# A change to a kernel

A Trainium2 kernel in raw Bass. Each change is traced through the code before it is run; then its result is given, and at the end why.

## The inputs

From the reference program:

~~~python
D_MODEL = 1024
BATCH = 1
SEQ = 256
DEPTH = 1
PLE_DIM = 256
D_POOL = 512
POOL_WINDOWS = (2, 4, 8, 16)
N_POOL_GROUPS = len(POOL_WINDOWS)
POOL_GROUP = D_POOL // N_POOL_GROUPS
D_ATTN = D_MODEL - D_POOL
N_HEADS = 8
HEAD_DIM = D_ATTN // N_HEADS
MOBA_BLOCK = 256
MOBA_TOPK = 3
Q_CHUNK = 32
NUM_BUCKETS = 32
MAX_DISTANCE = 128
D_FF = 2816
CONV_WIDTH = 3
EPS = 1e-6
D_IN = D_POOL + 3 * D_ATTN
DEPTH_2 = 2
N_MEM = 256
N_MIXERS = 3
HEAD_DIM_2 = 64
MIX_HEADS = 12
MIX_WIDTH = MIX_HEADS * HEAD_DIM_2
XA_HEADS = 4
XA_WIDTH = XA_HEADS * HEAD_DIM_2
OUT_IN = MIX_WIDTH + XA_WIDTH
ROPE_THETA = 500000.0
ROT_DIM = HEAD_DIM_2 // 4
LN_EPS = 1e-5
RMS_EPS = 1e-6
DEEPNORM_ALPHA = (2.0 * DEPTH_2) ** 0.25
DEEPNORM_BETA = (8.0 * DEPTH_2) ** -0.25
NSA_KV_HEADS = 4
NSA_GROUP = MIX_HEADS // NSA_KV_HEADS
NSA_KV_WIDTH = NSA_KV_HEADS * HEAD_DIM_2
CMP_LEN = 32
CMP_STRIDE = 16
CMP_HIDDEN = 128
SEL_BLOCK = 64
SEL_TOPK = 16
WINDOW = 512
NSA_QBLOCK = 32
MLA_Q_RANK = 256
def setup_inputs(seed=0):
    out = dict(first_inputs(seed))
    for name, value in second_inputs(seed + 1).items():
        if name != "x":
            out[name + "_2"] = value
    return out
def setup_inputs(seed=0):
    import zlib
    import numpy as np
    out = dict(_drawn_inputs(seed))
    spreads = {}
    factors = {'conv_b': 3.584,
     'nsa_cmp_pe_2': 6.227,
     'mla_q_norm_2': 8.0,
     'mla_kv_norm_2': 8.0,
     'moe_b_grp_2': 6.314,
     'moe_b_exp_2': 8.0}
    for name, (base, spread) in spreads.items():
        noise = np.random.default_rng([zlib.crc32(name.encode()), seed]).standard_normal(out[name].shape)
        drawn = base * np.exp(spread * noise) if base else spread * noise
        out[name] = __import__('jax').numpy.asarray(drawn.astype(out[name].dtype))
    for name, factor in factors.items():
        out[name] = (out[name] * factor).astype(out[name].dtype)
    return out
~~~

## The kernel

This version passes the check below. Parts that the changes do not touch are left out, as marked.

~~~python
from contextlib import ExitStack
import numpy as np
import concourse.bass as bass
from concourse import mybir
F32 = mybir.dt.float32
F32R = mybir.dt.float32r
I32 = mybir.dt.int32
ALU = mybir.AluOpType
ACT = mybir.ActivationFunctionType
AX = mybir.AxisListType
T, D = 256, 1024
KC = 8
BIG = 1.0e30
# ... lines 14 to 17 left out
NCMP = 15
# ... lines 19 to 28 left out
def constants():
# ... lines 30 to 46 left out
    inv = np.concatenate([
# ... lines 48 to 52 left out
    cok = (end[None, :] <= t[:, None]).astype(np.float32).reshape(2, 128, NCMP).transpose(1, 0, 2)
# ... lines 54 to 61 left out
C_ID, C_MASK, C_COK, C_INV, C_CNT, C_RANK, C_FLIP, C_UP, C_ONE, C_IOTA = 0, 128, 384, 414, 438, 502, 506, 634, 762, 890
# ... lines 63 to 68 left out
class Banks:
# ... lines 70 to 72 left out
    def plan(self, stage, n, banks, own=True):
# ... lines 74 to 79 left out
    def work(self, stage, n, own=True):
        self.plan(stage, n, [(self.turn + i) % 4 for i in range(4)], own)
        self.turn = (self.turn + n) % 4
    def ap(self, stage, i):
        return self.psum[self.at[stage, i][0]]
# ... lines 85 to 102 left out
class Own:
    def __init__(self, sem):
        self.sem, self.n = sem, 0
    def step(self, ins):
        self.n += 1
        ins.then_inc(self.sem, 1)
# ... lines 109 to 114 left out
def build(nc, ins, out, const, onehot, scratch):
    ctx = ExitStack()
    with ctx:
        def sb(name, shape, dt=F32):
            return ctx.enter_context(nc.sbuf_tensor(name, shape, dt))
        def sem(name):
            return ctx.enter_context(nc.semaphore(name))
        s_cst, s_mem, s_xin, s_early, s_small, s_bias, s_p, s_out = (
            sem(f"s_{n}") for n in ("cst", "mem", "xin", "early", "small", "bias", "p", "out"))
# ... lines 124 to 134 left out
        s_relx, s_angle, s_trig = (
            sem(f"s_{n}") for n in ("relx", "angle", "trig"))
# ... lines 137 to 148 left out
        B = Banks(psum, [sem(f"s_full{i}") for i in range(8)], [sem(f"s_evac{i}") for i in range(8)])
# ... lines 150 to 157 left out
        with ExitStack() as same:
            hTr, yTr = (same.enter_context(nc.sbuf_tensor(n, [128, KC, T], F32R)) for n in ("hTr", "yTr"))
# ... lines 160 to 163 left out
        colv = sb("colv", [128, 112])
# ... lines 165 to 177 left out
        mv = sb("mv", [128, 2, 2, T])
        wge = sb("wge", [128, 2, KC, 20])
        bge = sb("bge", [128, 2, 20])
        w2c = sb("w2c", [128, 2, 64])
        ident = cst[:, C_ID:C_ID + 128]
        mask = cst[:, C_MASK:C_MASK + 256]
        cok = cst[:, C_COK:C_COK + 30].rearrange("p (t n) -> p t n", t=2)
        inv = cst[:, C_INV:C_INV + 24]
# ... lines 186 to 195 left out
        PSC, QN, KN, CW, CB, NROWS = 16, 20, 22, 23, 89, 111
        mem = ar(2 * D).rearrange("p (t d) -> p t d", t=2)
        memT = ar(KC * T).rearrange("p (c t) -> p c t", c=KC)
        qk1 = ar(8 * T).rearrange("p (g t) -> p g t", g=8)
        qT, kT = qk1[:, 0:4, :], qk1[:, 4:8, :]
        rows = ar(128)
        relx = ar(8)
        oh = ar(384)
        rb = ar(384)
        pes = ar(128)
        btab = ar(8 * 256).rearrange("p (h s) -> p h s", h=8)
        wpool = ar(4 * 128).rearrange("p (g d) -> p g d", g=4)
# ... lines 208 to 250 left out
        posi = sm(3).bitcast(I32)
# ... lines 252 to 257 left out
        ang = sm(72).rearrange("p (k n) -> p k n", k=3)
        trig = sm(144).rearrange("p (q k n) -> p q k n", q=2, k=3)
        kk_ = sm(72).rearrange("p (k n) -> p k n", k=3)
        posf = sm(3)
        peT = sm(32)
        cbias = sm(30).rearrange("p (t n) -> p t n", t=2)
# ... lines 264 to 285 left out
        def cols(w, kc, n0, n):
            return (lambda a: a[:, 0:kc * n].rearrange("p (c n) -> p c n", c=kc),
                    w[:, n0:n0 + n].rearrange("(c p) n -> p c n", p=128))
        w_in, w_up, w_down, w_n = ins["w_in"][0], ins["w_up"][0], ins["w_down"][0], ins["nsa_w_in_2"][0]
        w_m, w_kv, w_o2 = ins["mla_w_in_2"][0], ins["mem_w_kv_2"], ins["w_out_2"]
        units, piece, name_of = [], [], {}
        def unit(name, parts, m=0, n=0):
            u = len(units)
            name_of[name] = u
            before = units[u - 3]["parts_so_far"] if u >= 3 else 0
            units.append(dict(parts=parts, parts_so_far=before + len(parts), pieces=(len(piece), len(piece) + n)))
            for j in range(n):
# ... lines 298 to 311 stand in the diff
                            for gv in range(2)], 1024, 4)
        for u in range(6):
            n = min(4, NJ - 4 * u)
            unit(f"dn{u}", [(lambda a, n=n: a[:, 0:n * 1024].rearrange("p (c n) -> p c n", c=n),
                             w_down[u * 512:u * 512 + n * 128, :].rearrange("(c p) n -> p c n", p=128))], 1024, n)
        unit("ple", [(lambda a: a[:, 0:2048].rearrange("p (c n) -> p c n", c=2),
                      ins["w_ple"][0].rearrange("(c p) n -> p c n", p=128))])
        for c in range(2):
            by_cols(f"pg{c}", ins["w_ple_gate"][0], c * 512, 512)
# ... lines 321 to 323 left out
        unit("cmp", [(lambda a, kv=kv: a[:, kv * 2048:kv * 2048 + 2048].rearrange("p (c h) -> p c h", c=16),
                      ins["nsa_cmp_w1_2"][0, kv].rearrange("(c p) h -> p c h", p=128)) for kv in range(2)])
# ... lines 326 to 329 left out
        unit("uq", [(lambda a: a[:, 0:2304].rearrange("p (c n) -> p c n", c=2),
                     ins["mla_w_uq_2"][0].rearrange("(c p) n -> p c n", p=128))])
        unit("ukv", [(lambda a: a[:, 0:1536], ins["mla_w_ukv_2"][0])])
# ... lines 333 to 338 left out
        def first_piece(name):
            return units[name_of[name]]["pieces"][0]
        def used(p, c):
            return s_pc, 2 * p + 1 + c
        def expert_unit(i, k):
            kind, ex = ORDER[k]
            w = ins[{"g": "moe_w_gate_2", "u": "moe_w_up_2", "d": "moe_w_down_2"}[kind]][i, ex]
# ... lines 346 to 348 left out
        def half_loaded(i, k, h):
            n = sum(1 for j in range(48) if j % 5 == k % 5)
# ... lines 351 to 359 stand in the diff
        def attention_tiles(a, jobs, pairs):
            settled[a] = list(B.drains)
            B.plan(f"t{a}", jobs, [3, 4, 5])
            B.plan(f"o{a}", pairs, [6, 7], own=False)
# ... lines 364 to 370 stand in the diff
        B.plan("dn", 4, [4, 5, 6, 7], own=False)
        B.work("ple", 4)
        B.work("x2", 4)
        B.work("pg", 4, own=False)
        B.work("x3", 4)
        B.work("n", 12, own=False)
        B.work("kc", 6)
        for kv in range(2):
            B.work(f"ch{kv}", 1)
            B.work(f"cc{kv}", 1)
        for stage, n in (("qt", 3), ("kt", 1), ("cs", 2), ("ks", 3), ("kw", 3), ("xq", 1), ("pt", 6)):
            B.work(stage, n)
        attention_tiles(1, 32, 8)
        B.work("oa", 4, own=False)
        def moe_tiles(i):
            for t in range(2):
                B.work(f"xr{i}{t}", 2)
                B.work(f"lg{i}{t}", 1)
            B.work(f"lt{i}", 1)
            B.work(f"ct{i}", 1)
# ... lines 391 to 393 left out
        B.work("x4", 4)
        B.work("m", 4, own=False)
        for stage, n in (("xq2", 1), ("cq", 1), ("ck", 1)):
            B.work(stage, n)
        for n in range(6):
            B.work(f"mp{n}", 2)
            if n >= 2:
                B.work(f"mt{n - 2}", 2)
        for n in (4, 5):
            B.work(f"mt{n}", 2)
        attention_tiles(2, 32, 8)
        B.work("ob", 4, own=False)
# ... lines 406 to 422 left out
        def nsa(h, t):
            mk, w = msk(t)
            r, c, kv = 64 * (h % 2), h // 2, h // 3
            q = qT2[r:r + 64, c, t * 128:t * 128 + 128]
            return dict(
                S=[(q, ksT[r:r + 64, kv + 1 - h % 2, 0:w], w, mk, sgt[:, t, 3 * h + 1:3 * h + 2]),
                   (q, kwT[r:r + 64, kv + 1 - h % 2, 0:w], w, mk, sgt[:, t, 3 * h + 2:3 * h + 3])],
                v=[[pj[:, s, 1536 + kv * 64:1536 + kv * 64 + 64] for s in range(2)],
                   [pj[:, s, 2048 + kv * 64:2048 + kv * 64 + 64] for s in range(2)]],
                extra=[(kcm[1][0:NCMP, kv, :], PcT[h][0:NCMP, t * 128:t * 128 + 128])])
        def mla(h, t):
            mk, w = msk(t)
            return dict(S=[(qT3[0:96, h, t * 128:t * 128 + 128], kT3[0:96, h, 0:w], w, mk, None)],
                        v=[[vm[:, s, h, :] for s in range(2)]])
        def cross(i, xq):
            def make(h, t):
                r, c = 64 * (h % 2), h // 2
                return dict(S=[(xq[r:r + 64, c, t * 128:t * 128 + 128], mkT[r:r + 64, i, c, :], 256, None, None)],
                            v=[[mv[:, i, s, h * 64:h * 64 + 64] for s in range(2)]])
# ... lines 442 to 459 left out
        for ex in range(16):
# ... lines 461 to 465 left out
            elif ex % 2 == 0:
# ... lines 467 to 471 left out
        def sync_program(e):
            stage_of = {"mk0": ("mk0", 0), "mv0": ("mv0", 1), "mk1": ("mk1", 0), "mv1": ("mv1", 1), "ple": ("ple", 3),
# ... lines 474 to 479 left out
            def load(name, wait=True):
                u = name_of[name]
                if wait and u >= 3:
# ... lines 483 to 492 stand in the diff
                src = ins[name]
                if name == "conv_w":
# ... lines 495 to 497 left out
                e.dma_start(rows[at:at + view, :], src).then_inc(s_early, 16)
                at += view
            e.dma_start(relx[0:32, :], ins["rel_bias"]).then_inc(s_early, 16)
            e.dma_start(oh[0:33, :], onehot).then_inc(s_early, 16)
            for k in range(2):
                e.dma_start(pes[16 * k:16 * k + 16, :],
                            ins["nsa_cmp_pe_2"][0, k].rearrange("(c q) d -> c (q d)", q=2)).then_inc(s_early, 16)
            pcol = ins["positions_2"].rearrange("a t -> t a")
# ... lines 506 to 512 stand in the diff
            e.dma_start(pin, ins["p"][0, 0].rearrange("(t p) d -> p t d", p=128)).then_inc(s_p, 16)
            for name in names[names.index("up1"):names.index("oa1") + 1]:
                load(name)
# ... lines 516 to 518 left out
            def expert_loads(i, held, after):
# ... lines 520 to 529 left out
                with e.If(n <= CAP):
                    for k in range(5, 48):
                        kind, ex = ORDER[k - 5]
                        for h in range(2):
# ... lines 534 to 536 left out
                            elif c <= 4:
# ... lines 538 to 541 left out
                    if after:
                        e.wait_ge(s["dn"], 30)
                        load(after[0], False)
                        e.wait_ge(s["mcut"], 124)
                        load(after[1], False)
                        e.wait_ge(s["dn"], 32)
                        load(after[2], False)
                with e.Else():
# ... lines 550 to 558 left out
                    if after:
                        e.wait_ge(s["dn"], 16)
                        for name in after:
                            load(name, False)
            expert_loads(0, ("oa0", "cmp", "oa1"), ("m0", "m1", "ob0"))
            for name in ("uq", "ukv", "ob1"):
                load(name)
# ... lines 566 to 570 left out
        def tensor_program(e):
# ... lines 572 to 576 left out
            def await_empty(*stages):
                for stage in stages:
                    for sem_, n in B.all_empty(stage):
                        e.wait_ge(sem_, n)
            def turn_row(stage, i0, t, src):
                for c in range(2):
                    bk = claim(stage, i0 + c)
                    for q in range(4):
                        kc = 4 * c + q
                        ins_ = e.transpose(bk[:, q * 128:q * 128 + 128], src[:, t, kc * 128:kc * 128 + 128], ident)
                    ins_.then_inc(B.sem_full(stage, i0 + c))
# ... lines 588 to 595 left out
            def mem_k(i):
                e.wait_ge(*loaded(f"mk{i}"))
                wv = slot_of(f"mk{i}")[:, 0:KC * 256].rearrange("p (c n) -> p c n", c=KC)
                bk = claim(f"mk{i}", 0)
                for q in range(2):
                    for k in range(KC):
                        ins_ = e.matmul(bk[:, q * 256:q * 256 + 256], wv[:, k, q * 128:q * 128 + 128], memT[:, k, :],
                                        start=(k == 0), stop=(k == KC - 1))
                ins_.then_inc(B.sem_full(f"mk{i}", 0))
            def mem_v(i):
                e.wait_ge(*loaded(f"mv{i}"))
                wv = slot_of(f"mv{i}")[:, 0:KC * 256].rearrange("p (c n) -> p c n", c=KC)
                for t in range(2):
                    bk = claim(f"mv{i}", t)
                    for k in range(KC):
                        ins_ = e.matmul(bk[:, 0:256], memT[:, k, t * 128:t * 128 + 128], wv[:, k, :],
                                        start=(k == 0), stop=(k == KC - 1))
                    ins_.then_inc(B.sem_full(f"mv{i}", t))
# ... lines 614 to 629 left out
            def feat3(stage, i0, pair, n, chunk, p0):
                bks = [claim(stage, i0 + c) for c in range(2)]
                for j in range(4):
                    pc = cut(p0 + j)
                    for c in range(2):
                        for h in range(2):
                            for q in range(2):
                                o = q * n + chunk(c, h)
                                ins_ = three(bks[c][:, h * 256:h * 256 + 256], [a[:, o:o + 128] for a in pc],
                                             [a[:, 2 * j + q, :] for a in pair], j == 0 and q == 0 and h == 0,
                                             j == 3 and q == 1 and h == 1, True)
                        ins_.then_inc(s_pc)
            def pairs(c, h):
# ... lines 643 to 653 left out
            def attention(a):
# ... lines 655 to 658 left out
                for i in range(n + 3):
                    if i < n:
# ... lines 661 to 667 left out
                        for q, (lq, kk, w, mk, gt) in enumerate(j["S"]):
# ... lines 669 to 678 left out
                    if i >= 3:
# ... lines 680 to 684 left out
                        hp, t = j["half"] * 64, j["t"]
                        mm = [(j["v"][q][s], Tb[j["J"] % 3][:, o * 128:o * 128 + 128]) for o, (q, s) in enumerate(j["todo"])]
                        mm += j.get("extra", [])
# ... lines 688 to 703 stand in the diff
            bk = claim("rb", 0)
            e.wait_ge(s_relx, 1)
# ... lines 706 to 714 stand in the diff
            e.wait_ge(s_bias, 16 * 9)
            for c in range(4):
                bk = claim("bt", c)
# ... lines 718 to 720 left out
            e.wait_ge(s_small, 16 * 11)
            for g in range(4):
                bk = claim("mix", g)
                e.wait_ge(s_mix, g + 1)
# ... lines 725 to 736 stand in the diff
            e.wait_ge(s_p, 16)
            bk = claim("p", 0)
            for q in range(4):
# ... lines 740 to 742 left out
            p0 = first_piece("dn0")
# ... lines 744 to 758 left out
            await_empty("p")
# ... lines 760 to 767 left out
            for t in range(2):
                e.wait_ge(s_x[t], 2)
                turn_row("x2", 2 * t, t, x)
            await_empty("x2")
            out_proj("pg", h1, first_piece("pg0"))
            for t in range(2):
                e.wait_ge(s_x[t], 3)
                turn_row("x3", 2 * t, t, x)
            await_empty("x3")
            for c in range(6):
                tok3("n", 2 * c, h1, 512 if c < 5 else 36, first_piece(f"n{c}"))
            await_empty("n")
# ... lines 780 to 790 left out
            await_empty("kc")
            for kv in range(2):
# ... lines 793 to 800 left out
                for h in range(4):
                    ins_ = e.matmul(bk[0:NCMP, h * 64:h * 64 + 64], hid[:, kv, h * 15:h * 15 + 15], w2c[:, kv, :],
# ... lines 803 to 808 left out
            for h in range(5):
                ins_ = e.transpose(bk[:, h * 15:h * 15 + 15], kcp[0:NCMP, h * 64:h * 64 + 128], ident[0:NCMP, 0:NCMP])
            ins_.then_inc(B.sem_full("kt", 0))
            await_empty("qt", "kt")
# ... lines 813 to 829 left out
            await_empty("o1")
            out_proj("oa", (yTr, hTr), first_piece("oa0"))
            def experts(i):
                s = s_m[i]
                for t in range(2):
                    e.wait_ge(s_x[t], 4 + 2 * i)
                    turn_row(f"xr{i}{t}", 0, t, x)
                    await_empty(f"xr{i}{t}")
# ... lines 838 to 842 left out
                await_empty(f"lg{i}0", f"lg{i}1")
# ... lines 844 to 1013 left out
            await_empty("x4")
            tok3("m", 0, h1, 512, first_piece("m0"))
            tok3("m", 2, h1, 160, first_piece("m1"))
            await_empty("m")
# ... lines 1018 to 1041 left out
            def turn_heads(n):
# ... lines 1043 to 1046 left out
                else:
                    await_empty(f"mp{n}")
# ... lines 1049 to 1057 left out
            await_empty("cq", "ck")
# ... lines 1059 to 1065 left out
            await_empty("o2")
            out_proj("ob", (yTr, hTr), first_piece("ob0"))
            experts(1)
        def vector_program(e):
            own, root, hi, job_tile = Own(s_dve), Tally(), Tally(), Tally()
            def settle():
                e.wait_ge(s_dve, own.n)
            def evac(stage, i, dst, src, scale=None, full=None):
                e.wait_ge(*(full or B.full(stage, i)))
                if scale is None:
                    e.tensor_copy(dst, src).then_inc(B.sem_empty(stage, i))
                else:
                    e.tensor_scalar(dst, src, scale, None, ALU.mult).then_inc(B.sem_empty(stage, i))
# ... lines 1079 to 1092 left out
            def inverse_root(dst, src, eps, scale):
                e.tensor_scalar(dst, src, scale, eps, ALU.mult, ALU.add).then_inc(s_var)
# ... lines 1095 to 1105 left out
            def add_normed(t, gain_loads, squares):
# ... lines 1107 to 1114 left out
                e.tensor_tensor(x[:, t, :], x[:, t, :], z[:, t, :], ALU.add).then_inc(s_x[t])
            def add_stats(stage, i, t, hf, full):
                half = slice(hf * 512, hf * 512 + 512)
                e.wait_ge(*full)
                e.scalar_tensor_tensor(z[:, t, half], x[:, t, half], ALPHA, B.ap(stage, i)[:, :],
                                       ALU.mult, ALU.add).then_inc(B.sem_empty(stage, i))
                e.wait_ge(*B.empty(stage, i))
                own.step(e.bn_stats(st[:, t, hf, :], z[:, t, half]))
            def layer_norm(t, gain_loads):
# ... lines 1124 to 1132 left out
                else:
# ... lines 1134 to 1136 left out
                    e.tensor_tensor(x[:, t, :], z[:, t, :], gains[1][:, :], ALU.add).then_inc(s_x[t])
            def rope(x1, x2, k, lo, hi_, heads, tmp, p=128):
                n = hi_ - lo
                c, s = trig[0:p, 0, k, lo:hi_], trig[0:p, 1, k, lo:hi_]
# ... lines 1141 to 1150 left out
                return e.tensor_tensor(x2, tmp[2], tmp[3], ALU.add)
            def attention(a, out_dst):
                jobs, before = attn[a], jobs_before[a]
                n = len(jobs)
                for i in range(n + 4):
                    if i < n:
# ... lines 1157 to 1164 left out
                        for q, (lq, kk, w, mk, gt) in enumerate(j["S"]):
                            c = slice(q * 256, q * 256 + w)
                            if mk is not None:
                                e.tensor_tensor_reduce(L[:, c], psum[i % 3][:, c], mk, 1.0, 3.0e38, ALU.add, ALU.min,
# ... lines 1169 to 1171 left out
                    if 1 <= i <= n:
# ... lines 1173 to 1178 left out
                        for q, (lq, kk, w, mk, gt) in enumerate(j["S"]):
# ... lines 1180 to 1189 left out
                        if J >= 3:
                            e.wait_ge(s_pv, J - 2)
                        e.tensor_copy(Tb[J % 3][:, 0:w], B.ap(f"t{a}", i - 2)[:, 0:w]).then_inc(B.sem_empty(f"t{a}", i - 2))
# ... lines 1193 to 1220 stand in the diff
                own.step(e.tensor_scalar(kk_, kk_, MAGIC, None, ALU.add))
                settle()
                own.step(e.tensor_scalar(kk_, kk_, MAGIC, None, ALU.subtract))
                cur = ang
                for part in two_pi_parts():
                    settle()
                    own.step(e.scalar_tensor_tensor(trig[:, q, :, :], kk_, -part, cur, ALU.mult, ALU.add))
                    cur = trig[:, q, :, :]
                if q == 0:
# ... lines 1230 to 1248 stand in the diff
            for c in range(4):
                evac("bt", c, btab[:, 2 * c:2 * c + 2, :], B.ap("bt", c)[:, :].rearrange("p (h s) -> p h s", h=2))
            e.wait_ge(*B.empty("bt", 3))
            attention(0, 4)
            e.wait_ge(*B.empty("rows", 0))
            for g in range(4):
                low("mix", g, hTr[:, g, :], B.ap("mix", g)[:, 0:256], yTr[:, g, :], colv[:, PSC + g:PSC + g + 1])
            p0 = first_piece("out0")
            cut(p0 + 4, p0 + 8)
            for t in range(2):
                evac("out", t, z[:, t, 0:512], B.ap("out", t)[:, :], None, used(p0 + 3, t))
# ... lines 1260 to 1271 stand in the diff
                for sh in (1, 2):
                    for j in (2 * u, 2 * u + 1):
                        if sh == 1:
# ... lines 1275 to 1277 left out
                        ins_ = e.scalar_tensor_tensor(c[:, sh:T], b[:, 0:T - sh], colv[:, CW + i * NJ + j:CW + i * NJ + j + 1],
                                                      c[:, sh:T], ALU.mult, ALU.add)
# ... lines 1280 to 1288 left out
            p0 = first_piece("dn0")
# ... lines 1290 to 1295 left out
            p0 = first_piece("pg0")
            cut(p0, p0 + 2)
            for t in range(2):
                turned_low("x2", 2 * t, t, (hTr, yTr))
# ... lines 1300 to 1303 left out
            for o in range(4):
# ... lines 1305 to 1310 left out
                else:
                    own.step(ins_)
                    settle()
                    ins_ = e.tensor_tensor(x[:, t, half], x[:, t, half], sgm[:, t, half], ALU.add)
                    if hf:
                        ins_.then_inc(s_x[1])
            for t in range(2):
                turned_low("x3", 2 * t, t, (hTr, yTr))
            for c in range(6):
                p0 = first_piece(f"n{c}")
# ... lines 1321 to 1326 left out
            e.wait_ge(s_trig, 1)
# ... lines 1328 to 1343 left out
            tk = [a[0:NCMP, 0:32].rearrange("p (h d) -> p h d", h=4) for a in tmp4]
            rope(kcm[0][0:NCMP, :, 0:8], kcm[0][0:NCMP, :, 8:16], 2, 0, 8, [4], tk, NCMP).then_inc(s_kcr)
# ... lines 1346 to 1354 left out
            for t in range(2):
                p3 = pc3[t]
                e.wait_ge(*B.full("cs", t))
                e.scalar_tensor_tensor(p3, B.ap("cs", t)[:, 0:180].rearrange("p (h n) -> p h n", h=12), -1.0,
                                       cbias[:, t, :].unsqueeze(1).broadcast_to([128, 12, NCMP]), ALU.mult,
                                       ALU.add).then_inc(B.sem_empty("cs", t))
# ... lines 1361 to 1367 left out
            for t in range(2):
# ... lines 1369 to 1384 left out
                e.tensor_tensor(p3, p3, cms[:, 3, :].unsqueeze(2).broadcast_to([128, 12, NCMP]), ALU.mult).then_inc(s_pcn)
# ... lines 1386 to 1407 left out
            def experts(i):
# ... lines 1409 to 1413 left out
                e.wait_ge(s_small, 16 * 11)
                b = B.ap(f"lt{i}", 0)
                e.tensor_tensor(lg, b[:, 0:40].rearrange("p (t n) -> p t n", t=2),
                                bge[:, i, :].unsqueeze(1).broadcast_to([128, 2, 20]), ALU.add).then_inc(B.sem_empty(f"lt{i}", 0))
# ... lines 1418 to 1453 left out
                e.scalar_tensor_tensor(pos, pick.rearrange("p t g j -> p (t g j)"), -1000.0, b[:, 0:32],
                                       ALU.mult, ALU.add).then_inc(B.sem_empty(f"ct{i}", 0))
# ... lines 1456 to 1547 left out
            for n, w in enumerate((256, 128)):
                e.tensor_scalar(rsm[:, n, :], sqm[:, n, :], 1.0 / w, 1e-6, ALU.mult, ALU.add).then_inc(s_var)
# ... lines 1550 to 1590 left out
            mixed("ob", "ob0", 5, first_piece("ob0"))
            experts(1)
        def scalar_program(e):
            own, squares = Own(s_act), Tally()
            def settle():
                e.wait_ge(s_act, own.n)
            def evac(stage, i, dst, src, scale=None, full=None):
                e.wait_ge(*(full or B.full(stage, i)))
                if scale is None:
                    e.copy(dst, src).then_inc(B.sem_empty(stage, i))
                else:
                    e.mul(dst, src, scale).then_inc(B.sem_empty(stage, i))
# ... lines 1603 to 1629 left out
            def attention(a, out_dst):
                jobs = attn[a]
                n = len(jobs)
                for i in range(n + 4):
                    if i < n:
# ... lines 1635 to 1641 left out
                        for q, (lq, kk, w, mk, gt) in enumerate(j["S"]):
                            c = slice(q * 256, q * 256 + w)
                            e.wait_ge(s_mx, j["q0"] + q + 1)
                            src = psum[i % 3] if mk is None else Lb[J % 2]
# ... lines 1646 to 1652 left out
                            e.wait_ge(s_pv, J - 2)
                        e.copy(Tb[J % 3][:, 0:w], B.ap(f"t{a}", i - 2)[:, 0:w]).then_inc(B.sem_empty(f"t{a}", i - 2))
                    if 3 <= i <= n + 2 and jobs[i - 3]["last"]:
# ... lines 1656 to 1683 stand in the diff
                evac(stage, 0, dst[:, 0:2, :], B.ap(stage, 0)[:, :].rearrange("p (c t) -> p c t", c=2),
                     -0.125 if stage == "q" else None, used(p0 + 3, 0))
# ... lines 1686 to 1691 stand in the diff
                high("mix", g, yTr[:, g, :], B.ap("mix", g)[:, 0:256], colv[:, PSC + g:PSC + g + 1])
            p0 = first_piece("out0")
            cast(p0 + 4, p0 + 8)
            for t in range(2):
                half_squares("out", t, t, 0)
            for t in range(2):
# ... lines 1698 to 1709 stand in the diff
                for c, j in enumerate((2 * u, 2 * u + 1)):
                    e.wait_ge(*used(p0 + 3, c))
                    if j >= 3:
                        e.wait_ge(s_gl, j - 2)
                    e.activation(cbs[j % 3], B.ap("up", j)[:, 0:256], ACT.Identity, bias=colv[:, CB + j:CB + j + 1],
                                 scale=colv[:, CW + 2 * NJ + j:CW + 2 * NJ + j + 1]).then_inc(s_cv1)
# ... lines 1716 to 1724 left out
            p0 = first_piece("dn0")
# ... lines 1726 to 1731 left out
            p0 = first_piece("pg0")
            cast(p0, p0 + 2)
            for t in range(2):
                turned_high("x2", 2 * t, t, hTr)
# ... lines 1736 to 1743 left out
            for t in range(2):
                turned_high("x3", 2 * t, t, hTr)
            for c in range(6):
                p0 = first_piece(f"n{c}")
# ... lines 1748 to 1764 left out
            for kv in range(2):
# ... lines 1766 to 1770 left out
                evac(f"cc{kv}", 0, kcm[kv][0:NCMP, :, :], B.ap(f"cc{kv}", 0)[0:NCMP, 0:256].rearrange("p (h d) -> p h d", h=4))
# ... lines 1772 to 1781 left out
            for c in (0, 2, 4):
                evac("pt", c, PcT2[c][0:NCMP, :, :], B.ap("pt", c)[0:NCMP, :].rearrange("p (h t) -> p h t", h=2))
            attention(1, 0)
            p0 = first_piece("oa0")
            cast(p0 + 4, p0 + 8)
            def cast_expert(i, s, c):
                ex, gv, j = c // 8, c // 4 % 2, c % 4
                k = ORDER.index(("gu"[gv], ex))
# ... lines 1790 to 1820 left out
            def few_tokens(i, s):
# ... lines 1822 to 1849 left out
                for ex in range(16):
# ... lines 1851 to 1863 left out
                    elif ex % 2 == 0:
# ... lines 1865 to 1892 left out
            p0 = first_piece("m0")
            cast(p0, p0 + 2)
            for t in range(2):
                turned_high("x4", 2 * t, t, hTr)
            cast(p0 + 2, p0 + 4)
            for n, (c0, w) in enumerate(((0, 512), (512, 160))):
                p0 = first_piece(f"m{n}")
# ... lines 1900 to 1934 left out
            p0 = first_piece("ob0")
            cast(p0 + 4, p0 + 8)
            experts(1)
        def pool_program(e):
            root = Tally()
            def gain(i, row):
                e.dma_start(gains[i][:, :], row.partition_broadcast(128)).then_inc(s_g[i], 16)
            def inverse_root(dst):
                e.wait_ge(s_var, root.next())
                e.drain()
# ... lines 1945 to 1951 stand in the diff
            e.wait_ge(s_early, 16 * 14)
            e.drain()
            e.memset(relx[32:33, :], 1.0).then_inc(s_relx)
            e.wait_ge(*B.empty("rb", 0))
            e.dma_start(scratch, rb[0:8, :]).then_inc(s_bias, 16)
            e.wait_ge(s_bias, 16)
            e.wait_ge(*B.full("h1", 3))
# ... lines 1959 to 1961 left out
            gain(1, ins["g_mix_post"][0])
            e.wait_ge(s_z, 2)
            gain(0, ins["g_ffn_pre"][0])
            for sem_, n in B.all_empty("u"):
                e.wait_ge(sem_, n)
            for g in range(4):
                src = uT[:, g, :]
                for k in range(g + 1):
# ... lines 1970 to 1974 left out
                    e.tensor_tensor(dst[:, sh:T], src[:, sh:T], src[:, 0:T - sh], ALU.add)
# ... lines 1976 to 1987 left out
            gain(1, ins["g_ffn_post"][0])
# ... lines 1989 to 1994 left out
            def norm_gains(i, jn):
                gain(0, ins["ln_g_2"][i, jn])
                gain(1, ins["ln_b_2"][i, jn])
            def add_shift(gain_loads, n):
# ... lines 1999 to 2001 left out
                e.tensor_tensor(x[:, 0, :], z[:, 0, :], gains[1][:, :], ALU.add).then_inc(s_x[0])
            e.wait_ge(s_x[1], 2)
            norm_gains(0, 0)
            for hf in range(2):
# ... lines 2006 to 2008 left out
                ins_ = e.tensor_tensor(x[:, 0, half], x[:, 0, half], sgm[:, 0, half], ALU.add)
# ... lines 2010 to 2013 left out
            for kv in range(2):
# ... lines 2015 to 2018 left out
                e.tensor_copy(X[:, 4, 0:32:2], peT[:, kv * 16:kv * 16 + 16]).then_inc(s_kcz)
# ... lines 2020 to 2133 left out
~~~

## The check

Each version is built for the chip and then run in the instruction-level simulator with its race detector on. The run must end, and the outputs must be finite and agree with the reference within bounds. A version can fail by a data race, a semaphore race, a deadlock, NaN or inf, wrong values, a read of memory that it has not written, or a refusal by the build. The simulator fills memory that was never written with NaN and refuses most reads of bytes that still belong to an earlier tile.

## Change 1, to the kernel above

~~~diff
--- before.py
+++ after.py
@@ -298,14 +298,13 @@
                 piece.append((u, j, m))
         def by_cols(name, w, n0, n):
             unit(name, [cols(w, KC, n0, n)], 2 * n, KC // 2)
-        unit("mk0", [cols(w_kv[0], KC, 0, 256)])
-        unit("mv0", [cols(w_kv[0], KC, 256, 256)])
         for c in range(4):
             by_cols(f"in{c}", w_in, c * 512, 512)
         for c in range(2):
             by_cols(f"out{c}", ins["w_out"][0], c * 512, 512)
-        unit("mk1", [cols(w_kv[1], KC, 0, 256)])
-        unit("mv1", [cols(w_kv[1], KC, 256, 256)])
+        for i in range(2):
+            unit(f"mk{i}", [cols(w_kv[i], KC, 0, 256)])
+            unit(f"mv{i}", [cols(w_kv[i], KC, 256, 256)])
         for u in range(NJ // 2):
             unit(f"up{u}", [(lambda a, gv=gv: a[:, 0:4096].rearrange("p (c n) -> p c n", c=8)[:, :, gv * 256:gv * 256 + 256],
                              w_up[:, gv * DFF + u * 256:gv * DFF + u * 256 + 256].rearrange("(c p) n -> p c n", p=128))
@@ -351,9 +350,11 @@
             return s_wh[k % 5][h], 16 * (i * n + k // 5 + 1)
         def expert_view(k):
             return slots[k % 5][:, :].rearrange("p (c n) -> p c n", n=1024 if ORDER[k][0] == "d" else 512)
-        for stage, n in (("memT", 4), ("mk0", 1), ("mv0", 2), ("h1", 4), ("rows", 1), ("rb", 1), ("pe", 1)):
-            B.work(stage, n)
-        for stage in ("u", "q", "k", "v"):
+        B.work("h1", 4)
+        B.work("u", 2, own=False)
+        for stage in ("rows", "rb", "pe"):
+            B.work(stage, 1)
+        for stage in ("q", "k", "v"):
             B.work(stage, 2, own=False)
         B.work("bt", 4)
         settled = {}
@@ -364,7 +365,7 @@
         attention_tiles(0, 16, 4)
         B.work("mix", 4)
         B.work("out", 4, own=False)
-        for stage, n in (("mk1", 1), ("h2a", 2), ("mv1", 2), ("h2b", 2)):
+        for stage, n in (("memT", 4), ("mk0", 1), ("h2a", 2), ("mv0", 2), ("h2b", 2), ("mk1", 1), ("mv1", 2)):
             B.work(stage, n)
         B.work("up", NJ, own=False)
         B.work("p", 1)
@@ -483,10 +484,9 @@
                     e.wait_ge(*consumed(names[u - 3]))
                 for dst, src in units[u]["parts"]:
                     e.dma_start(dst(slots[u % 3]), src).then_inc(s_w[u % 3], 16)
+            e.dma_start(x[:, :, :], ins["x"][0].rearrange("(t p) d -> p t d", p=128)).then_inc(s_xin, 16)
             e.dma_start(cst[:, :], const).then_inc(s_cst, 16)
-            e.dma_start(mem, ins["mem_2"][0].rearrange("(t p) d -> p t d", p=128)).then_inc(s_mem, 16)
-            load("mk0")
-            e.dma_start(x[:, :, :], ins["x"][0].rearrange("(t p) d -> p t d", p=128)).then_inc(s_xin, 16)
+            load("in0")
             at = 0
             for name, view in (("g_mix_pre", 8), ("g_ffn_pre", 8), ("pool_scale", 4), ("mla_q_norm_2", 2),
                                ("mla_kv_norm_2", 1), ("conv_w", 66), ("conv_b", 22)):
@@ -506,7 +506,18 @@
             for t in range(2):
                 e.dma_start(posi[:, t:t + 1], pcol[t * 128:t * 128 + 128, :]).then_inc(s_early, 16)
             e.dma_start(posi[0:NCMP, 2:3], pcol[31:256:16, :], allow_slow_non_contiguous=True).then_inc(s_early, 16)
-            for name in names[1:names.index("up0") + 1]:
+            load("in1")
+            e.dma_start(mem, ins["mem_2"][0].rearrange("(t p) d -> p t d", p=128)).then_inc(s_mem, 16)
+            for name in ("in2", "in3", "out0"):
+                load(name)
+            for i in range(2):
+                e.dma_start(wge[:, i, :, 0:4], ins["moe_w_grp_2"][i].rearrange("(c p) n -> p c n", p=128)).then_inc(s_small, 16)
+                e.dma_start(wge[:, i, :, 4:20], ins["moe_w_exp_2"][i].rearrange("(c p) n -> p c n", p=128)).then_inc(s_small, 16)
+                e.dma_start(bge[:, i, 0:4], ins["moe_b_grp_2"][i].partition_broadcast(128)).then_inc(s_small, 16)
+                e.dma_start(bge[:, i, 4:20], ins["moe_b_exp_2"][i].partition_broadcast(128)).then_inc(s_small, 16)
+                e.dma_start(w2c[:, i, :], ins["nsa_cmp_w2_2"][0, i]).then_inc(s_small, 16)
+            e.dma_start(wpool, ins["w_pool"][0].rearrange("g c d -> c g d")).then_inc(s_small, 16)
+            for name in names[names.index("out1"):names.index("up0") + 1]:
                 load(name)
             e.wait_ge(*B.full("h2a", 1))
             e.wait_ge(*B.full("h2b", 1))
@@ -688,16 +699,13 @@
                         for o, (l, r) in enumerate(mm):
                             ins_ = e.matmul(ob[hp:hp + 64, t * 128:t * 128 + 128], l, r, start=(o == 0), stop=(o == len(mm) - 1))
                         ins_.then_inc(s_pv)
-            e.wait_ge(s_mem, 16)
             e.wait_ge(s_cst, 16)
-            for t in range(2):
-                turn_row("memT", 2 * t, t, mem)
-            await_empty("memT")
-            mem_k(0)
-            mem_v(0)
             for t in range(2):
                 e.wait_ge(s_z, t + 1)
                 turn_row("h1", 2 * t, t, z)
+            await_empty("h1")
+            h1 = (hTr, yTr)
+            feat3("u", 0, h1, 512, pairs, first_piece("in0"))
             e.wait_ge(s_early, 16 * 14)
             bk = claim("rows", 0)
             e.transpose(bk[:, 0:NROWS], rows[0:NROWS, :], ident[0:NROWS, 0:NROWS]).then_inc(B.sem_full("rows", 0))
@@ -706,9 +714,6 @@
             e.matmul(bk[0:8, 0:384], relx[0:33, :], oh[0:33, :], start=True, stop=True).then_inc(B.sem_full("rb", 0))
             bk = claim("pe", 0)
             e.transpose(bk[:, 0:32], pes[0:32, :], ident[0:32, 0:32]).then_inc(B.sem_full("pe", 0))
-            await_empty("h1")
-            h1 = (hTr, yTr)
-            feat3("u", 0, h1, 512, pairs, first_piece("in0"))
             feat3("q", 0, h1, 512, pairs, first_piece("in1"))
             feat3("k", 0, h1, 512, pairs, first_piece("in2"))
             tok3("v", 0, h1, 512, first_piece("in3"))
@@ -725,12 +730,18 @@
                 e.matmul(bk[:, 0:256], wpool[:, g, :], uT[:, g, :], start=True, stop=True).then_inc(B.sem_full("mix", g))
             await_empty("o0", "mix")
             out_proj("out", (yTr, hTr), first_piece("out0"))
-            mem_k(1)
+            e.wait_ge(s_mem, 16)
+            for t in range(2):
+                turn_row("memT", 2 * t, t, mem)
+            await_empty("memT")
+            mem_k(0)
             e.wait_ge(s_z, 3)
             turn_row("h2a", 0, 0, z)
-            mem_v(1)
+            mem_v(0)
             e.wait_ge(s_z, 4)
             turn_row("h2b", 0, 1, z)
+            mem_k(1)
+            mem_v(1)
             await_empty("h2a", "h2b")
             for u in range(NJ // 2):
                 feat3("up", 2 * u, h1, 512, lambda c, h: h * 256 + c * 128, first_piece(f"up{u}"))
@@ -1193,28 +1204,24 @@
                     if 3 <= i <= n + 2 and jobs[i - 3]["last"]:
                         p = jobs[i - 3]["pair"]
                         low(f"o{a}", p, hTr[:, out_dst + p, :], B.ap(f"o{a}", p)[:, 0:256], yTr[:, out_dst + p, :])
-            for t in range(2):
-                evac("memT", 2 * t + 1, memT[:, 4:8, t * 128:t * 128 + 128],
-                     B.ap("memT", 2 * t + 1)[:, :].rearrange("p (c t) -> p c t", c=4))
             e.wait_ge(s_xin, 16)
             for t in range(2):
                 normed(t, 1, t + 1)
-            evac("mv0", 0, mv[:, 0, 0, :], B.ap("mv0", 0)[:, 0:256])
             for t in range(2):
                 turned_low("h1", 2 * t, t, (hTr, yTr))
             cut(0, 4)
-            evac("rows", 0, colv[:, 0:NROWS], B.ap("rows", 0)[:, 0:NROWS])
-            own.step(e.memset(posf, 0.0))
-            settle()
-            e.wait_ge(s_early, 16 * 14)
-            e.tensor_copy(posf[:, 0:2], posi[:, 0:2])
-            own.step(e.tensor_copy(posf[0:NCMP, 2:3], posi[0:NCMP, 2:3]))
-            settle()
-            e.wait_ge(s_cst, 16)
-            for k in range(3):
-                ins_ = e.tensor_scalar(ang[:, k, :], inv, posf[:, k:k + 1], None, ALU.mult)
-            own.step(ins_)
-            for q, shift in ((0, 0.25), (1, 0.0)):
+            def angles():
+                own.step(e.memset(posf, 0.0))
+                settle()
+                e.wait_ge(s_early, 16 * 14)
+                e.tensor_copy(posf[:, 0:2], posi[:, 0:2])
+                own.step(e.tensor_copy(posf[0:NCMP, 2:3], posi[0:NCMP, 2:3]))
+                settle()
+                e.wait_ge(s_cst, 16)
+                for k in range(3):
+                    ins_ = e.tensor_scalar(ang[:, k, :], inv, posf[:, k:k + 1], None, ALU.mult)
+                own.step(ins_)
+            def reduced(q, shift):
                 settle()
                 own.step(e.tensor_scalar(kk_, ang, TWO_PI_INV, shift, ALU.mult, ALU.add))
                 settle()
@@ -1230,19 +1237,22 @@
                     settle()
                     own.step(e.tensor_scalar(trig[:, 0, :, :], trig[:, 0, :, :], float(np.pi / 2), None, ALU.add))
                 settle()
-                ins_ = e.tensor_scalar(trig[:, q, :, :], trig[:, q, :, :], 3.14159, -3.14159, ALU.min, ALU.max)
-                if q == 0:
-                    own.step(ins_)
-                else:
-                    ins_.then_inc(s_angle)
-            evac("rb", 0, rb[0:8, :], B.ap("rb", 0)[0:8, 0:384])
-            evac("pe", 0, peT, B.ap("pe", 0)[:, 0:32])
-            own.step(e.tensor_scalar(cbias, cok, -1.0, BIG, ALU.add, ALU.mult))
+                return e.tensor_scalar(trig[:, q, :, :], trig[:, q, :, :], 3.14159, -3.14159, ALU.min, ALU.max)
             for n, (stage, dst) in enumerate((("u", uT), ("q", qT), ("k", kT))):
                 p0 = first_piece(f"in{n}")
                 cut(p0 + 4, p0 + 8)
                 evac(stage, 1, dst[:, 2:4, :], B.ap(stage, 1)[:, :].rearrange("p (c t) -> p c t", c=2),
                      -0.125 if stage == "q" else None, used(p0 + 3, 1))
+                if stage == "u":
+                    evac("rows", 0, colv[:, 0:NROWS], B.ap("rows", 0)[:, 0:NROWS])
+                    evac("rb", 0, rb[0:8, :], B.ap("rb", 0)[0:8, 0:384])
+                    evac("pe", 0, peT, B.ap("pe", 0)[:, 0:32])
+                    angles()
+                elif stage == "q":
+                    own.step(reduced(0, 0.25))
+                else:
+                    reduced(1, 0.0).then_inc(s_angle)
+            own.step(e.tensor_scalar(cbias, cok, -1.0, BIG, ALU.add, ALU.mult))
             p0 = first_piece("in3")
             cut(p0 + 4, p0 + 8)
             evac("v", 1, vt[:, 1, :], B.ap("v", 1)[:, :], None, used(p0 + 3, 1))
@@ -1260,12 +1270,17 @@
             for t in range(2):
                 evac("out", 2 + t, z[:, t, 512:1024], B.ap("out", 2 + t)[:, :], None, (s_pc, 2 * p0 + (16 if t else 9)))
                 add_normed(t, 1, 3 + t)
+                if t == 0:
+                    for i in range(2):
+                        evac("memT", 2 * i + 1, memT[:, 4:8, i * 128:i * 128 + 128],
+                             B.ap("memT", 2 * i + 1)[:, :].rearrange("p (c t) -> p c t", c=4))
                 normed(t, 2, 3 + t)
             turned_low("h2a", 0, 0, (hTr, yTr))
-            evac("mv1", 0, mv[:, 1, 0, :], B.ap("mv1", 0)[:, 0:256])
+            evac("mv0", 0, mv[:, 0, 0, :], B.ap("mv0", 0)[:, 0:256])
             turned_low("h2b", 0, 1, (hTr, yTr))
             p0 = first_piece("up0")
             cut(p0, p0 + 4)
+            evac("mv1", 0, mv[:, 1, 0, :], B.ap("mv1", 0)[:, 0:256])
             for u in range(NJ // 2):
                 p0 = first_piece(f"up{u}")
                 cut(p0 + 4, p0 + 8)
@@ -1656,28 +1671,14 @@
                         p = jobs[i - 3]["pair"]
                         high(f"o{a}", p, yTr[:, out_dst + p, :], B.ap(f"o{a}", p)[:, 0:256], None,
                              (s_pv, jobs[i - 3]["J"] + 1))
-            for i in range(2):
-                e.dma_start(wge[:, i, :, 0:4], ins["moe_w_grp_2"][i].rearrange("(c p) n -> p c n", p=128)).then_inc(s_small, 16)
-                e.dma_start(wge[:, i, :, 4:20], ins["moe_w_exp_2"][i].rearrange("(c p) n -> p c n", p=128)).then_inc(s_small, 16)
-                e.dma_start(bge[:, i, 0:4], ins["moe_b_grp_2"][i].partition_broadcast(128)).then_inc(s_small, 16)
-                e.dma_start(bge[:, i, 4:20], ins["moe_b_exp_2"][i].partition_broadcast(128)).then_inc(s_small, 16)
-                e.dma_start(w2c[:, i, :], ins["nsa_cmp_w2_2"][0, i]).then_inc(s_small, 16)
-            e.dma_start(wpool, ins["w_pool"][0].rearrange("g c d -> c g d")).then_inc(s_small, 16)
-            for t in range(2):
-                evac("memT", 2 * t, memT[:, 0:4, t * 128:t * 128 + 128],
-                     B.ap("memT", 2 * t)[:, :].rearrange("p (c t) -> p c t", c=4))
             e.wait_ge(s_xin, 16)
             for t in range(2):
                 row_squares(t)
             def mem_k(i):
                 evac(f"mk{i}", 0, mkT[:, i, :, :], B.ap(f"mk{i}", 0)[:, :].rearrange("p (c t) -> p c t", c=2))
-            mem_k(0)
-            evac("mv0", 1, mv[:, 0, 1, :], B.ap("mv0", 1)[:, 0:256])
             for t in range(2):
                 turned_high("h1", 2 * t, t, hTr)
             cast(0, 4)
-            e.wait_ge(s_angle, 1)
-            e.activation(trig, trig, ACT.Sin).then_inc(s_trig)
             for n, (stage, dst) in enumerate((("u", uT), ("q", qT), ("k", kT))):
                 p0 = first_piece(f"in{n}")
                 cast(p0 + 4, p0 + 8)
@@ -1686,6 +1687,8 @@
             p0 = first_piece("in3")
             cast(p0 + 4, p0 + 8)
             evac("v", 0, vt[:, 0, :], B.ap("v", 0)[:, :], None, used(p0 + 3, 0))
+            e.wait_ge(s_angle, 1)
+            e.activation(trig, trig, ACT.Sin).then_inc(s_trig)
             attention(0, 4)
             e.wait_ge(*B.empty("rows", 0))
             for g in range(4):
@@ -1698,12 +1701,18 @@
                 half_squares("out", 2 + t, t, 1)
                 e.wait_ge(s_x[t], 1)
                 row_squares(t)
-            mem_k(1)
+                if t == 0:
+                    for i in range(2):
+                        evac("memT", 2 * i, memT[:, 0:4, i * 128:i * 128 + 128],
+                             B.ap("memT", 2 * i)[:, :].rearrange("p (c t) -> p c t", c=4))
+            mem_k(0)
             turned_high("h2a", 0, 0, hTr)
-            evac("mv1", 1, mv[:, 1, 1, :], B.ap("mv1", 1)[:, 0:256])
+            evac("mv0", 1, mv[:, 0, 1, :], B.ap("mv0", 1)[:, 0:256])
             turned_high("h2b", 0, 1, hTr)
             p0 = first_piece("up0")
             cast(p0, p0 + 4)
+            mem_k(1)
+            evac("mv1", 1, mv[:, 1, 1, :], B.ap("mv1", 1)[:, 0:256])
             for u in range(NJ // 2):
                 p0 = first_piece(f"up{u}")
                 cast(p0 + 4, p0 + 8)
@@ -1945,7 +1954,6 @@
                 e.tensor_tensor(dst, dst, half_pow[:, 0:dst.shape[-1]], ALU.pow).then_inc(s_rstd)
             e.drain()
             e.memset(half_pow, -0.5)
-            e.wait_ge(s_mem, 16)
             gain(0, ins["g_mix_pre"][0])
             for t in range(2):
                 inverse_root(rstd[:, t:t + 1])
~~~

### Trace

1. The diff, hunk by hunk.
 - Units: in0-3 and out0-1 become units 0-5; mk0, mv0, mk1, mv1 become 6-9. This moves the weight slots (u % 3).
 - Plan: h1, u, rows, rb, pe, q, k, v, bt; memT and mk0/mv0 move after "out".
 - Plan after "out": memT, mk0, h2a, mv0, h2b, mk1, mv1.
 - Sync: x first, then cst, in0, the early loads, in1, mem, in2, in3, out0, the 11 s_small loads, out1 onward.
 - Tensor: u moves ahead of rows/rb/pe; the memT transposes, `mem_k(0)` and `mem_v(0)` move after `out_proj("out")`, and `mem_k(1)` and `mem_v(1)` move behind h2b.
 - Vector: memT evacuations leave the start; angle work is split among u, q and k; memT 1 and 3 are evacuated inside the "out" loop at t == 0; mv0 and mv1 follow.
 - Scalar: s_small DMAs leave; Sin moves after v; memT 0 and 2 are evacuated in its "out" loop at t == 0; mk and mv evacuations move.
 - Pool: the wait on s_mem is removed.

2. Units and pieces. The units mk0, mv0, mk1, mv1 pass no piece count, so n = 0 and `piece` is unaffected by their move. in0 still owns pieces 0-3, in1 4-7, in2 8-11, in3 12-15, out0 16-19, out1 20-23. `cut(0, 4)` and `first_piece(...)` stay consistent. `load("in0")`, `load("in1")` and in2 are units 0-2 and need no slot wait; in3 (unit 3) waits on in0, and so on. The sync list then resumes at `names.index("out1")`, so no unit is skipped or loaded twice as far as up0.

3. Load counts. s_early: seven row loads, relx, oh, two pes, two posi, one posi strip = 14, matching `16 * 14`. s_small: 2 × 5 + 1 = 11, matching `16 * 11`, with the same destinations as before. They now sit behind `load("out0")`, which waits for in1 to be consumed. Consumption of in1 comes from the cuts of its pieces in the u trip, which wait on no s_small; "mix" is the first visible reader. That closes.

4. Banks at the front. `work` rotates over four banks and advances `turn` by n. From turn 0 (`turn` is taken as starting at 0; a different start shifts all banks alike): h1 0,1,2,3; u 0,1; rows 2; rb 3; pe 0; q 1,2; k 3,0; v 1,2; bt 3,0,1,2. That is 15 tiles before bt. The tensor order is h1, u, rows, rb, pe, q, k, v, bt, the same as the plan. Can rows wait on something later? It takes bank 2 from h1 tile 2, evacuated before `await_empty("h1")`. pe takes bank 0 from u tile 0, which scalar evacuates in its n = 0 trip. Vector evacuates u tile 1, then rows, rb, pe, and only then goes to q. No cycle here.

5. The angle work. Does scalar still see the angles? The last `reduced(1, 0.0).then_inc(s_angle)` is in the k trip, and scalar waits `s_angle, 1` after v. Vector reaches k without needing Sin. `reduced` starts with `settle()`, and `own.step(reduced(0, 0.25))` is counted before `reduced(1, 0.0)` settles. The s_early and s_cst waits remain in `angles()`. The final `s_trig` wait is far later. Closed.

6. Banks after attention. attention(0) uses banks 0-2 for scores and 3-7 for tiles and outputs, and does not call `work`. bt leaves turn at 19 mod 4 = 3. mix: 3,0,1,2. out: 3,0,1,2. memT: 3,0,1,2. Therefore out 0 and memT 0 share bank 3, out 1 and memT 1 share bank 0, out 2 and memT 2 share bank 1, and out 3 and memT 3 share bank 2. Whatever the starting turn, two consecutive four-tile stages map tile i onto the same bank.

7. Tensor side of that stretch. After `out_proj("out", ...)` it runs `e.wait_ge(s_mem, 16)` and `turn_row("memT", 2 * t, t, mem)`. For t = 0 it claims memT 0 and 1, for t = 1 memT 2 and 3. Each `claim(stage, i0 + c)` precedes the transposes that overwrite the bank; its body is left out, but the plan's per-bank `s_evac` counts serve to hold the bank until its former tile is drained. So memT 3 is written after out 3 is emptied.

8. Vector side, run by hand. First loop: evac out 0, evac out 1. Second loop, t = 0: `evac("out", 2 + t, ...)` empties out 2; `add_normed(0, ...)`; then, because `t == 0`, i = 0: evac memT 1; i = 1: evac `memT` tile `2 * i + 1` = 3. That begins with `e.wait_ge(*B.full("memT", 3))`. Only at t = 1 does vector issue `evac("out", 3, ...)`, whose `then_inc(B.sem_empty(stage, i))` releases bank 2.

9. Is there another source for the release of out 3? Scalar's `half_squares("out", 2 + t, t, 1)` at t = 1 has its body left out; even if it counts toward drains, vector's own increment is still part of the total. Scalar at t = 0 does half_squares of out 2, waits `s_x[t]`, then evacuates memT 0 and 2. memT 2 needs bank 1 from out 2, which vector frees at t = 0. Scalar can go on to t = 1, but it does not perform vector's evacuation.

10. The cycle. Vector waits for memT 3 full. The tensor queue raises that after the transposes following `claim("memT", 3)`. That claim waits for out 3 empty in bank 2. Vector raises that only after the wait it is stuck on. The vector program is issued in order, so nothing lets the later evac pass. This holds on every schedule. If the claim did not wait, the transpose would overwrite out 3 before it was read, which the passing kernel's bank scheme exists to prevent; the Trainium skill's PSUM page says the chip itself neither arbitrates nor stalls on a shared bank.

11. Remaining places. After memT: mk0 bank 3, h2a 0,1, mv0 2,3, h2b 0,1, mk1 2, mv1 3,0, in tensor order; turn ends at 1, as it did before (41 tiles either way), so later stages keep their banks. Whether `mem` and `memT` now share arena bytes with something live during attention rests on left-out lines, and that point is not reached before the stop. Pool's removed wait guarded only pacing of the gain load.

12. Weighing. The front reordering is consistent in banks, counts and pieces. The memT evacuation placed at t == 0 demands tile 3 before the same engine frees the bank that tile needs. Forecast: tensor and vector wait on each other in the "out" stage, and the run hangs.

Verdict before the run: it deadlocks (chance of passing: 4 in 100).

### Result

The version deadlocked.

~~~text
DeadlockException: Deadlock detected!
simulate(): machine quiescent with 15 timeline(s) still parked — deadlock:
  Core 0: PE waits for ACT, ACT waits for DVE, DVE waits for PE.
  The program has branches, so an instruction said to be still to come may never run.
  Core 0: PE is stuck at I-1536 (Matmult, kernel.py:597): s_evac2 (Sem215) is 6 and must be >= 7. ACT I-14151 (TensorCopy, kernel.py:1615) would add 1, but comes 14 instructions after I-14125, where ACT is stuck; 38 more instructions would add to it.
  Core 0: ACT is stuck at I-14125 (EventSemaphore, just before kernel.py:1643): s_evac2 (Sem215) is 6 and must be >= 7. DVE I-11221 (TensorCopy, kernel.py:1087) would add 1, but DVE is stuck at it; 38 more instructions would add to it.
  Core 0: DVE is stuck at I-11221 (TensorCopy, kernel.py:1087): s_full2 (Sem207) is 4 and must be >= 5. PE I-1539 (Matmult, kernel.py:597) would add 1, but c
~~~

## Trying a fix

Steps 8 to 10 found it. DVE at I-11221 wants `s_full2` 5, memT 3; PE at I-1536 wants `s_evac2` 7, out 3's drain, still ahead in DVE's order. ACT's wait for 7 is likely `half_squares` of out 3. The vector pair must follow out 3's evacuation.

~~~diff
--- before.py
+++ after.py
@@ -1271,5 +1271,5 @@
                 evac("out", 2 + t, z[:, t, 512:1024], B.ap("out", 2 + t)[:, :], None, (s_pc, 2 * p0 + (16 if t else 9)))
                 add_normed(t, 1, 3 + t)
-                if t == 0:
+                if t == 1:
                     for i in range(2):
                         evac("memT", 2 * i + 1, memT[:, 4:8, i * 128:i * 128 + 128],
~~~

Vector now drains out 3 before it waits for memT 3. Scalar's memT 0 and 2 need only out 0, 1 and 2, already drained, so scalar reaches the squares that the second `add_normed` needs. Bank totals stay. The risk is a hidden fault in left-out arena lines: `mem` and `memT` now live later, and mk1 and mv1 read `memT` after h2b, on which sync's load of `pin` waits. Passing is more likely than not. Chance of passing: 70 in 100.

The patched version passed the check.

The pass confirms that moving the vector pair behind out 3's evacuation ends the wait. It does not show how much room the left-out arena lines leave; the patched version was not run on a chip. The patch cures the fault and keeps the reordering. The try's sentence that the vector pair must follow out 3's evacuation is too strict: only the wait for memT 3 had to follow it. Moving the pair together gives up only an early drain: memT 1, whose bank out 1 has already left, now also waits until out 3 is evacuated.

## Why change 1 failed

An engine's wait for a tile must not stand before its own later instruction that drains the bank which the tile needs. The rule comes from the code's bank semaphores. Before the change memT stood first in the plan, with no earlier tile for vector to drain. The Trainium skill has engines run independent streams joined by semaphores, with VectorE strict FIFO, so a chip would hang too.

The trace in hindsight. The forecast was right. Steps 8 to 10 decided it, on the bank map of step 6, and they hold. The message confirms step 4's start at turn 0. Step 7 rested on the left-out body of `claim`, and PE's stop settles that it waits. Step 9 left `half_squares` open; ACT's stop shows that it likely waits for vector's drain, so ACT is parked behind the two, and the cycle closes without it. Step 11's doubt about the arena bytes and its reading of Pool's removed wait on s_mem rested on left-out lines. Its clause that the arena point is not reached before the stop is false: sync loads `mem` right after `load("in1")`, and PE runs attention(0) and claims memT 0 to 2 before it stops at memT 3. The patched version keeps both changes and passed.

To carry over. When evacuations move in a kernel with rotating banks, write each tile's bank beside its predecessor in that bank, and check that no engine waits for the new tile before its own later instruction drains the old one.
